# A change to a kernel

A Trainium2 kernel in Tile. Each change is traced through the code before it is run; then its result is given, and at the end why.

## The inputs

From the reference program:

~~~python
D_MODEL = 1024
BATCH = 1
SEQ = 2048
DEPTH = 1
CHUNK = 64
N_LEFT_CHUNKS = 8
A_HEADS = 8
A_HEAD_DIM = 64
A_WIDTH = A_HEADS * A_HEAD_DIM
REL_CLIP = 128
R_HEADS = 8
R_KEY_DIM = 64
R_VAL_DIM = 128
R_QK_WIDTH = R_HEADS * R_KEY_DIM
R_V_WIDTH = R_HEADS * R_VAL_DIM
ROPE_BASE = 10000.0
NORM_EPS = 1e-6
GN_EPS = 1e-5
NEG_INF = -1e30
IN_SPLITS = (A_WIDTH, A_WIDTH, A_WIDTH, A_WIDTH, R_QK_WIDTH, R_QK_WIDTH, R_V_WIDTH, R_V_WIDTH, D_MODEL, D_MODEL)
IN_WIDTH = 4 * A_WIDTH + 2 * R_QK_WIDTH + 2 * R_V_WIDTH + 2 * D_MODEL
kernel_name = "hybrid_chunk_attn_retention_gated"
_drawn_inputs = setup_inputs
def setup_inputs(seed: int = 0) -> dict:
    key = jax.random.key(seed)
    ks = jax.random.split(key, 10)
    x = jax.random.normal(ks[0], (BATCH, SEQ, D_MODEL), jnp.float32)
    norm_gain = 1.0 + 0.01 * jax.random.normal(ks[1], (DEPTH, D_MODEL), jnp.float32)
    w_in = jax.random.normal(ks[2], (DEPTH, D_MODEL, IN_WIDTH), jnp.float32) * D_MODEL ** -0.5
    rel_bias = 0.5 * jax.random.normal(ks[3], (DEPTH, A_HEADS, 2 * REL_CLIP + 1), jnp.float32)
    gn_gain = 1.0 + 0.01 * jax.random.normal(ks[4], (DEPTH, R_V_WIDTH), jnp.float32)
    w_out_attn = jax.random.normal(ks[5], (DEPTH, A_WIDTH, D_MODEL), jnp.float32) * A_WIDTH ** -0.5
    w_out_ret = jax.random.normal(ks[6], (DEPTH, R_V_WIDTH, D_MODEL), jnp.float32) * R_V_WIDTH ** -0.5
    w_out = jax.random.normal(ks[7], (DEPTH, D_MODEL, D_MODEL), jnp.float32) * D_MODEL ** -0.5
    final_gain = 1.0 + 0.01 * jax.random.normal(ks[8], (D_MODEL,), jnp.float32)
    return {"x": x, "norm_gain": norm_gain, "w_in": w_in, "rel_bias": rel_bias,
            "gn_gain": gn_gain, "w_out_attn": w_out_attn, "w_out_ret": w_out_ret,
            "w_out": w_out, "final_gain": final_gain}
def setup_inputs(seed=0):
    import zlib
    import numpy as np
    out = dict(_drawn_inputs(seed))
    spreads = {}
    factors = {'norm_gain': 7.951, 'rel_bias': 5.108, 'gn_gain': 8.0, 'final_gain': 5.996}
    for name, (base, spread) in spreads.items():
        noise = np.random.default_rng([zlib.crc32(name.encode()), seed]).standard_normal(out[name].shape)
        drawn = base * np.exp(spread * noise) if base else spread * noise
        out[name] = __import__('jax').numpy.asarray(drawn.astype(out[name].dtype))
    for name, factor in factors.items():
        out[name] = (out[name] * factor).astype(out[name].dtype)
    return out
~~~

## The kernel

This version passes the check below. Parts that the changes do not touch are left out, as marked.

~~~python
from collections import deque
from contextlib import ExitStack
import numpy as np
import concourse.bass as bass
import concourse.tile as tile
from concourse import mybir
from concourse._compat import with_exitstack
from concourse.masks import make_identity
F32 = mybir.dt.float32
F32R = mybir.dt.float32r
BF16 = mybir.dt.bfloat16
I32 = mybir.dt.int32
# ... lines 13 to 17 left out
P = 128
SEQ = 2048
DM = 1024
CHUNK = 64
HEADS = 8
HD = 64
DV = 128
B = 512
NB = SEQ // B
T = 256
WIN = 640
ROPE_BASE = 10000.0
NORM_EPS = 1e-6
GN_EPS = 1e-5
MASK = 1e30
RSQRT_MAGIC = 1597463007.0
C_QA, C_KA, C_VA, C_GA = 0, 512, 1024, 1536
C_QR, C_KR, C_VR, C_GR = 2048, 2560, 3072, 4096
C_MA, C_MR = 5120, 6144
ORDERS = {"p": (0, 4, 1, 2, 3, 5, 6), "g": (0, 1, 3, 2, 4, 5, 6)}
ORDERS["h"] = (0, 5, 1, 2, 4, 3, 6)
ORDERS["f"] = LAST = (0, 3, 1, 2, 4, 5, 6)
ORDERS["s"], ORDERS["o"], ORDERS["l"] = (0, 4, 3, 1, 2, 5, 6), (0, 4, 1, 2, 3, 5, 6), (0, 4, 1, 2, 5, 6, 3)
AHEAD = 3
PARTS = 8
RAWS = 3
# ... lines 44 to 50 stand in the diff
PR_BUFS = 4
ATT_FILLS = (1.0, 1.0)
PV_LAG = 3
RET_FILLS = (1.9, 2.2)
# ... lines 55 to 60 stand in the diff
ONE = 31
@with_exitstack
def hybrid_kernel(
    ctx: ExitStack,
    tc: tile.TileContext,
    x: bass.AP,
    norm_gain: bass.AP,
    w_in: bass.AP,
    rel_rev: bass.AP,
    gn_gain: bass.AP,
    w_out_attn: bass.AP,
    w_out_ret: bass.AP,
    w_out: bass.AP,
    final_gain: bass.AP,
    rot_k: bass.AP,
    rot_q: bass.AP,
    dmask: bass.AP,
    kdecay: bass.AP,
    onehot: bass.AP,
    out: bass.AP,
):
    nc = tc.nc
    gammas = [1.0 - 2.0 ** (-5.0 - h) for h in range(HEADS)]
    const = ctx.enter_context(tc.tile_pool(name="const", bufs=1))
    res = ctx.enter_context(tc.tile_pool(name="res", bufs=1))
    wp = ctx.enter_context(tc.tile_pool(name="wp", bufs=1))
    small = ctx.enter_context(tc.tile_pool(name="small", bufs=4))
    ps_acc = ctx.enter_context(tc.tile_pool(name="ps_acc", bufs=4, space=PSUM))
    dram = ctx.enter_context(tc.tile_pool(name="dram", bufs=1, space=DRAM))
    phase = [None]
    epool, xpool = [None], [None]
# ... lines 92 to 95 left out
    def C(name, dt=F32):
        return wp.tile([P, 512], dt, tag="c", bufs=CS, name=name)
    def E(name, dt=F32, shape=(P, 512)):
        return epool[0].tile(list(shape), dt, tag="e", name=name)
    def TR(name):
        return xpool[0].tile([P, 512], F32, tag="tr", name=name)
    def D(name, shape, dt=F32):
        return dram.tile(list(shape), dt, name=name)
    def open_phase(name, e_bufs, tr_bufs=0):
        st = ExitStack()
        phase[0] = st
        epool[0] = st.enter_context(tc.tile_pool(name=f"e_{name}", bufs=e_bufs, reuse_waits="tile"))
        if tr_bufs:
            xpool[0] = st.enter_context(
                tc.tile_pool(name=f"tr_{name}", bufs=tr_bufs, space=PSUM, reuse_waits="tile")
# ... lines 111 to 157 left out
    def rsqrt(v, y, tmp, hv):
# ... lines 159 to 163 left out
        if v.shape[-1] == 1:
# ... lines 165 to 168 left out
        for _ in range(3):
# ... lines 170 to 172 left out
    def split(dst_h, dst_l, src, eng=None):
        act.copy(dst_h, src)
        (eng or dve).tensor_tensor(dst_l, src, r32(dst_h), ALU.subtract)
    PRODUCTS = [(0, "b11", "x"), (4, "t2", "y"), (5, "t3", "v"), (1, "b21", "x"),
                (3, "t1", "z"), (2, "t4", "w"), (6, "b22", "z")]
# ... lines 178 to 187 left out
    def later(n, fn):
        order[0] += 1
        deferred.append((steps[0] + n, order[0], fn, free[0]))
        deferred.sort(key=lambda e: e[:2])
    def emit(at=0):
        _, _, fn, was = deferred.pop(at)
# ... lines 194 to 196 left out
    def put(lag, dst, src):
        later(lag, lambda: dma(dst, src))
    def soon(n, fn):
        later(n, fn) if ahead[0] else fn()
    def flush():
        while at := [n for n, e in enumerate(deferred) if not e[3]]:
            emit(at[0])
    class Chunk:
        def __init__(self, job, c):
            self.job, self.c = job, c
            self.raw, self.parts, self.b = None, {}, None
            self.ps, self.started, self.done, self.got = {}, set(), set(), {}
        def load(self, js=None):
            self.raw = self.raw or []
            for j in range(self.job.kh) if js is None else js:
                raw = wp.tile([P, 4, T], F32, tag="raw", bufs=RAWS, name=f"raw_{self.job.name}_{self.c}_{j}")
                (dma if self.job.resident else act.dma_start)(raw, self.job.stream(self.c, j))
                self.raw.append(raw)
        def half(self, j, c):
            if self.job.paired[self.c]:
                return self.raw[j].rearrange("p k (i h c) -> p k h i c", i=4, h=2)[:, :, c]
            return self.raw[j][:, :, c * P:(c + 1) * P]
        def shaped(self, t):
            return t.rearrange("p k (i c) -> p k i c", i=4) if self.job.paired[self.c] else t
        def make(self, key, src, eng):
            name = f"{self.job.name}_{self.c}_{key}"
            ws = [wp.tile([P, 4, P], F32R, tag="p", bufs=PARTS, name=f"w{i}_{name}") for i in "hl"]
            wh, wl = (self.shaped(w) for w in ws)
            act.copy(wh, src)
            soon(LO_LAG if strict[0] else 0, lambda: eng.tensor_tensor(wl, src, r32(wh), ALU.subtract))
# ... lines 227 to 242 left out
    SUMS_OF = (("t1", "b12", "b11"), ("t2", "b22", "t1"), ("t3", "b12", "b22"), ("t4", "b21", "t2"))
    SUM_AT = {
        "p": {0: ("t1", "t2"), 4: ("t3",), 3: ("t4",)},
        "g": {0: ("t1", "t2"), 2: ("t3",), 6: ("t4",)},
        "f": {0: ("t1", "t2"), 2: ("t3",), 6: ("t4",)},
        "first": {0: ("t1",), 3: ("t2",), 2: ("t3",), 5: ("t4",)},
        "second": {1: ("t1", "t2"), 2: ("t3",), 5: ("t4",)},
        "s": {0: ("t1",), 3: ("t2",), 1: ("t3",), 2: ("t4",)},
        "o": {0: ("t1", "t2"), 4: ("t3",), 3: ("t4",)},
        "l": {0: ("t1", "t2"), 4: ("t3",), 2: ("t4",)},
        "h": {0: ("t1", "t2", "t3"), 5: ("t4",)},
        "loose": {0: ("t1", "t2", "t3"), 3: ("t4",)},
    }
    class Strassen(Chunk):
# ... lines 257 to 259 left out
        def sum(self, dst, one, two, ring=None):
            b = self.b
            if dst in b:
                return
            name = f"{dst}_{self.job.name}_{self.c}"
            t = wp.tile([P, 4, P], F32, tag="t", bufs=SUMS, name=name) if ring is None else \
                ring(name).rearrange("p (k c) -> p k c", k=4)
            b[dst] = self.shaped(t)
            pool.tensor_tensor(b[dst], b[one], b[two], ALU.subtract)
        def before(self):
# ... lines 270 to 272 left out
            for k, q in enumerate(((1, 1), (1, 0), (0, 1), (0, 0)) if last else ((0, 0), (1, 1), (1, 0), (0, 1))):
                later(1 + 3 * k, lambda q=q: load(q))
        def sums(self, n):
            if self.b is None and len(self.raw or ()) == 2:
                self.b = {f"b{j + 1}{c + 1}": self.half(j, c) for j in range(2) for c in range(2)}
            for s in SUMS_OF:
                if s[0] in SUM_AT[self.job.orders[self.c] if strict[0] else "loose"].get(n, ()):
                    early = (self.c >= self.job.front or self.c == 0 and s[0] != "t4") and (
                        self.job.orders[self.c] != "h" or s[0] != "t3")
                    self.sum(*s, None if early else E)
        def prepare(self, n):
            self.sums(n)
            for s in SUMS_OF:
                if s[0] == PRODUCTS[n][1]:
                    self.sum(*s)
            late = pool if n in self.job.lo_pool else dve
            self.make(n, self.b[PRODUCTS[n][1]], late)
# ... lines 290 to 297 left out
        def gather(self, n):
# ... lines 299 to 305 left out
            elif n == 1:
                dve.tensor_tensor(self.u2, ps["y"], self.u2, ALU.add)
            elif n == 2:
                self.u3 = C(f"u3_{name}")
                dve.tensor_tensor(self.u3, ps["v"], self.u2, ALU.add)
            elif n == 3:
                self.epilogue(0, 0, ps["x"], True)
            elif n == 6:
                dve.tensor_tensor(self.u2, ps["z"], self.u2, ALU.add)
                self.epilogue(0, 1, self.u2, False)
            if n in (2, 4) and {2, 4} <= done:
                c22 = C(f"c22_{name}")
                dve.tensor_tensor(c22, ps["z"], self.u3, ALU.add)
                self.epilogue(1, 1, c22, False)
            if n in (2, 4, 5) and {2, 4, 5} <= done:
                dve.tensor_tensor(self.u3, ps["w"], self.u3, ALU.add)
                self.epilogue(1, 0, self.u3, False)
    class Side(Strassen):
        def __init__(self, job, c, a):
            super().__init__(job, c)
            self.a, self.tag = a, f"_{a}"
        def bank(self, name):
            if name not in self.ps:
                self.ps[name] = ACC(f"ps_{self.job.name}_{self.c}_{name}_{self.a}")
            return self.ps[name]
        def epilogue(self, i, j, src, ps):
            self.job.epilogue(self.c, i, j, src, ps, self.a)
    class Rows(Strassen):
        def __init__(self, job, c):
            super().__init__(job, c)
            self.sides = [Side(job, c, a) for a in range(2)]
# ... lines 337 to 386 stand in the diff
            wh, wl = (
                wp.tile([P, 4, P], F32R, tag="p", bufs=PARTS, name=f"w{i}_{name}")
                .rearrange("p k c -> p (k c)").rearrange("p (k c) -> p k c", k=2)
                for i in "hl"
            )
# ... lines 392 to 397 stand in the diff
            wh, wl = self.parts.pop(at)
            for side in self.sides:
                o = side.bank(bank)
                first = bank not in side.started and kk == 0
                for k in range(2):
                    for t in range(2):
                        tok = slice((2 * side.a + t) * P, (2 * side.a + t + 1) * P)
                        rh, rl = (R[m][i][:, 2 * kk + k, tok] for i in range(2))
                        for q, (r, w) in enumerate(((rh, wh), (rh, wl), (rl, wh))):
                            pe.matmul(
                                o[:, t * T:(t + 1) * T], r, w[:, k, :],
                                start=first and k + t + q == 0, stop=kk == 1 and k + t + q == 4,
                                skip_group_check=True,
                            )
                    if k == 0:
                        yield True
                if kk:
                    side.started.add(bank)
                    side.gather(n)
                if side.a == 0:
                    yield True
    class Plain(Chunk):
        def at(self, n):
            kh = self.job.kh
            return n // (2 * kh), n // kh % 2, n % kh
        def prepare(self, n):
            c, i, j = self.at(n)
            if i == 0:
                self.make((c, j), self.half(j, c), dve)
# ... lines 427 to 437 left out
    class Front(Chunk):
        def prepare(self, n):
# ... lines 440 to 446 left out
            dve.tensor_tensor(ws[1], src, r32(ws[0]), ALU.subtract)
# ... lines 448 to 454 left out
    class Job:
        def __init__(self, name, n, stream, epilogue, lo_pool=(), kh=2, resident=None, before=None, front=0, rows=()):
# ... lines 457 to 459 left out
            self.when = 0 if not resident else 2 * (kh - 1)
            self.lead = 1 if not resident else kh
            kind = lambda c: Plain if resident else Front if name == "p0" and c < front else \
                Rows if c in rows else Strassen
            self.chunks = [kind(c)(self, c) for c in range(n)]
            per = range(4 * kh) if resident else ORDERS[name[0]]
# ... lines 466 to 476 left out
            seq = [(c, k) for c in range(front, n) for k in (
                per if resident else ORDERS[self.orders[c]] if c not in rows else
                [(m, kk) for m in ORDERS["g"] for kk in range(2)])]
            if front:
                seq[:0] = [(c, n) for n in LAST for c in range(front)] if name == "p1" else [
                    (c, (i, j, h)) for i in range(2) for j in range(2) for c in range(front) for h in range(2)
                ]
                if name == "p1":
                    seq[1], seq[2] = seq[2], seq[1]
            self.seq = [(self.chunks[c], n) for c, n in seq]
            self.size = 4 * len(self.seq)
    ready = [0]
    seq = []
    def prime(n):
        while ready[0] < min(n, len(seq)):
            _, ch, k = seq[ready[0]]
            ch.prepare(k)
            ready[0] += 1
            if ahead[0] and strict[0] and ready[0] + 1 < len(seq):
                _, ch, k = seq[ready[0] + 1]
                if isinstance(ch, Strassen):
                    ch.sums(k)
    def dense(jobs):
        chunks = [ch for job in jobs for ch in job.chunks]
        following = dict(zip(chunks, chunks[1:]))
        starts = [k for k, (job, ch, n) in enumerate(seq) if isinstance(ch, Plain) and ch.at(n)[2] == 0]
        count, begins = {}, {}
# ... lines 504 to 510 stand in the diff
                sooner.pop(begins[ch] - lead)
        two_.raw, three.raw = [], []
        at = begins[one]
        sooner[at - 9], sooner[at - 6] = (one, [0]), (one, [1])
        first_out = jobs[-1].chunks[0]
        at = begins[first_out]
        for lead in RAW_LEADS:
            sooner.pop(at - lead)
        sooner[at - 8], sooner[at - 5] = (first_out, [0]), (first_out, [1])
        operands = {begins[ch] - 2: ch for ch in begins if ch.job.before}
        for at, (job, ch, n) in enumerate(seq):
            free[0] = job.name[0] == "g"
            count[ch] = count.get(ch, 0) + 1
            if at in sooner:
                ch2, js = sooner[at]
                if ch2.raw is None or js[0]:
                    len(ch2.raw or ()) == js[0] and ch2.load(js)
            if count[ch] == job.when + 1 and ch in following and following[ch].raw is None:
                following[ch].load()
            prime(at + ahead[0] + 1)
            while starts and starts[0] <= at + job.lead:
                _, ch2, n2 = seq[starts.pop(0)]
                ch2.before(n2)
            if at in operands:
                operands[at].before()
            for _ in ch.product(n):
                yield True
                free[0] = job.name[0] == "g"
            for fn in hooks.get((job.name, ch.c, n), ()):
                fn()
            yield True
    def step():
        steps[0] += 1
        while deferred and deferred[0][0] <= steps[0]:
            emit()
        going = next(stream[0], None) is not None
        free[0] = False
        while deferred and not going:
            emit()
        return going
    def fill(n):
        credit[0] += n
        while credit[0] >= 1.0 and steps[0] < limit[0] and step():
            credit[0] -= 1.0
        credit[0] = min(credit[0], 1.0)
    def run_to(n):
        while steps[0] < n and step():
            pass
# ... lines 559 to 566 left out
    def start_up():
        nc.scalar.dma_start(ng, norm_gain.rearrange("o (k p) -> p (o k)", p=P))
        act.mul(ng, ng, DM ** 0.5)
        ch = jobs[0].chunks[:2]
        xa, xb = ([[E(f"x{i}_{t}_{f}") for f in range(2)] for t in range(4)] for i in "ab")
        junks = [C(f"junk_{k}") for k in range(2)]
        raws = [wp.tile([P, 4, T], F32, tag="raw", bufs=RAWS, name=f"raw_f{n}") for n in range(3)]
        for c in jobs[0].chunks[:3]:
            c.raw = []
        left, right = slice(0, P), slice(P, T)
        ch[0].b = {"b11": raws[0][:, :, left], "b12": raws[0][:, :, right],
                   "b21": raws[1][:, :, left], "b22": raws[1][:, :, right]}
        ch[1].b = {"b11": raws[2][:, :, left], "b12": raws[2][:, :, right]}
# ... lines 580 to 582 left out
        def quarter(c, key):
            j, h = int(key[1]) - 1, int(key[2]) - 1
            dma(ch[c].b[key], w_cols(w_in, jobs[0].cols[c], 2, j)[:, :, h * P:(h + 1) * P])
        ss = {i: small.tile([P, 4, 2], F32, tag="ss", bufs=2, name=f"ss_{i}") for i in "ab"}
        nn = {i: [small.tile([P, 4], F32, tag=f"n{v}", bufs=2, name=f"n{v}_{i}") for v in range(4)] for i in "ab"}
        def squares(xs, i, t, on_dve=False):
            for f in range(2):
                junk = junks[on_dve].bitcast(BF16)[:, 512 * f:512 * f + 512]
                if on_dve:
                    dve.tensor_tensor_reduce(
                        junk, xs[t][f], xs[t][f], 1.0, 0.0, ALU.mult, ALU.add, ss[i][:, t, f:f + 1]
                    )
                else:
                    act.activation(junk, xs[t][f], AF.Square, accum_out=ss[i][:, t, f:f + 1])
        def chain(i, t0, t1):
            deviation(ss[i][:, t0:t1], *(n[:, t0:t1] for n in nn[i]))
        def scale(xs, i, t, f, on_act=False):
            r = nn[i][0][:, t:t + 1]
            if on_act:
                act.mul(xs[t][f], xs[t][f], r)
            else:
                dve.tensor_scalar(xs[t][f], xs[t][f], r, None, ALU.mult)
        def turn(ps, k, xs, f, ts=range(4)):
            for t in ts:
                pe.transpose(ps[:, t * P:(t + 1) * P], xs[t][f][:, k * P:(k + 1) * P], ident)
        def hi(m, k, ps, g):
            act.activation(R[m][0][:, k, :], ps, AF.Copy, scale=ng[:, g:g + 1])
        def lo(m, k, ps, g):
# ... lines 611 to 618 stand in the diff
            quarter(c, "b11")
            quarter(c, "b12")
        rows(xb, B, 0)
        rows(xb, B, 1)
        for c in range(2):
            quarter(c, "b21")
            quarter(c, "b22")
            rows(xb, B, 2 + c)
        ps = [TR(f"pa0_{k}") for k in range(4)]
        for t0 in (0, 2):
            for t in (t0, t0 + 1):
                squares(xa, "a", t)
            if t0:
                prime(1)
            chain("a", t0, t0 + 2)
            for t in (t0, t0 + 1):
                scale(xa, "a", t, 0, t == 3)
            for k in range(4):
                turn(ps[k], k, xa, 0, (t0, t0 + 1))
            if not t0:
                for t in (0, 1):
                    scale(xa, "a", t, 1)
        squares(xb, "b", 0)
# ... lines 642 to 649 left out
        a11 = [E(f"a11_{k}") for k in range(4)]
        for k in range(4):
            act.activation(a11[k], ps[k], AF.Copy, scale=ng[:, k:k + 1])
# ... lines 653 to 657 left out
        squares(xb, "b", 2, True)
        squares(xb, "b", 3)
        chain("b", 0, 4)
        for k in range(4):
            hi(1, k, ps[k], 4 + k)
            lo(1, k, ps[k], 4 + k)
        prime(6)
        a12 = [E(f"a12_{k}") for k in range(4)]
        run_to(16)
        for f in (0, 1):
            for t in range(4):
                scale(xb, "b", t, f, t % 2)
        prime(8)
        for k in range(4):
            act.activation(a12[k], ps[k], AF.Copy, scale=ng[:, 4 + k:5 + k])
        run_to(24)
        ps = [TR(f"p21_{k}") for k in range(4)]
        for k in range(4):
            turn(ps[k], k, xb, 0)
        for k in range(4):
            hi(6, k, ps[k], k)
            lo(6, k, ps[k], k)
            if k == 1:
# ... lines 681 to 687 stand in the diff
        run_to(36)
        ps = [TR(f"p22_{k}") for k in range(4)]
        for k in range(4):
            turn(ps[k], k, xb, 1)
        for k in range(4):
# ... lines 693 to 699 stand in the diff
        for k in range(4):
            dve.scalar_tensor_tensor(s1[k], ps[k], ng[:, 4 + k:5 + k], a21[k], ALU.mult, ALU.add)
            to_parts(4, k, s2[k])
        run_to(52)
        prime(17)
        for k in range(4):
            to_parts(5, k, s3[k])
        run_to(56)
        prime(18)
        for k in range(2):
            to_parts(6, k, s4[k])
        run_to(60)
        for k in range(2, 4):
            to_parts(6, k, s4[k])
        run_to(64)
        prime(19)
        for k in range(4):
            to_parts(3, k, s1[k])
    def second_half(at):
        ss = small.tile([P, 8, 2], F32, tag="ss8", bufs=1, name="ss8")
        rs = small.tile([P, 8], F32, tag="rs8", bufs=1, name="rs8")
        def norm(t):
            xs = [E(f"xn_{t}_{f}") for f in range(2)]
# ... lines 723 to 728 left out
        def chain():
            tiny = TR("tiny")
            y = tiny[:, 0:8]
            tmp, v = (small.tile([P, 8], F32, tag=f"{n}8", bufs=1, name=f"{n}8") for n in "tv")
# ... lines 733 to 736 left out
        def piece(k):
            tiles = {}
            def fetch(i, f):
                a = tiles[i, f] = E(f"xs_{k}_{i}_{f}", shape=(P, 4, P))
# ... lines 741 to 757 left out
            def first():
                s1 = tiles["s1"] = E(f"s1_{k}")
                pool.tensor_tensor(s1, tiles[1, 0], tiles[1, 1], ALU.add)
                store(2, tiles[1, 1], 2)
                store(3, s1, 4)
            def second():
                a11 = tiles[0, 0]
                s2 = tiles["s2"] = E(f"s2_{k}")
                dve.tensor_tensor(s2, tiles["s1"], a11, ALU.subtract)
                dve.tensor_tensor(tiles[1, 0], tiles[1, 0], a11, ALU.subtract)
                store(0, a11, 2)
                store(4, s2, 4)
                store(5, tiles[1, 0], 4)
            def third():
                a12 = tiles[0, 1]
                s4 = E(f"s4_{k}")
                pool.tensor_tensor(s4, a12, tiles["s2"], ALU.subtract)
                store(1, a12, 2)
                store(6, s4, 4)
# ... lines 777 to 785 left out
    def refill(m, k, src, lag, low=None):
# ... lines 787 to 789 left out
        later(lag + 2, lambda: (low or dve).tensor_tensor(wl, r32(wl), r32(wh), ALU.subtract))
    def reload(n):
        m, at = PRODUCTS[n][0], LAST.index(n)
# ... lines 793 to 795 left out
    def w_cols(w, col, n, j):
        rows = w.shape[1] // n
        return w[0, rows * j:rows * j + rows, col:col + T].rearrange("(k p) f -> p k f", p=P)
    def w_stream(w, cols, n=2):
        def stream(c, j):
            return w_cols(w, cols[c], n, j)
# ... lines 802 to 804 left out
    def two(name, shape=(P, 512)):
        return [E(f"{n}_{name}", F32R, shape) for n in "hl"]
    def ep_qa(cc, b, j, src, ps):
        p = 2 * cc + j
        def go():
            qh, ql = two(f"qa_{b}_{p}")
            act.mul(qh, src, -0.125)
            def rest():
                dve.scalar_tensor_tensor(ql, src, -0.125, r32(qh), ALU.mult, ALU.subtract)
# ... lines 814 to 817 left out
    def ep_ka(cc, b, j, src, ps):
        p = 2 * cc + j
        def go():
            kh, kl = two(f"ka_{b}_{p}")
            act.copy(kh, src)
            def rest():
                dve.tensor_tensor(kl, src, r32(kh), ALU.subtract)
# ... lines 825 to 835 left out
    def ep_va(cc, b, j, src, ps, a):
        parts = src.rearrange("p (t q u d) -> p q u t d", t=2, q=2, u=2)
        vt = []
        def high(q):
            vt.append(E(f"vat_{b}_{a}_{j}_{q}", F32R, (P, 2, 2, P)))
            act.copy(vt[q][:, :, :, 0:HD], parts[:, q])
        def low(q):
            dve.tensor_tensor(vt[q][:, :, :, HD:P], parts[:, q], r32(vt[q][:, :, :, 0:HD]), ALU.subtract)
            for u in range(2):
                dst = vascr[4 * j + 2 * q + u][b][:, T * a:T * a + T]
                put(PUT, r32(dst), r32(vt[q][:, u]).rearrange("p t c -> p (t c)"))
# ... lines 847 to 853 left out
        for t, src in zip(tables[kind, cc, b], two_):
            dma(t, src[:, b * B:(b + 1) * B])
    firsts = {}
    def ep_rotated(kind):
        def epilogue(cc, b, j, src, ps):
# ... lines 859 to 866 left out
            ts = [E(f"t{n}_{nm}") for n in range(2)]
            def cross(n):
                dve.tensor_tensor(ts[n], xs[1 - n], s, ALU.mult)
            def own(n):
                dve.tensor_tensor(xs[n], xs[n], c, ALU.mult)
            def both(n):
                dve.tensor_tensor(xs[n], xs[n], ts[n], ALU.add if n else ALU.subtract)
            late = 0 if b % 2 else ROT_LATE
            for n in range(2):
                later(late + 1 + n, lambda n=n: cross(n))
                later(late + 3 + 2 * n, lambda n=n: own(n))
                later(late + 4 + 2 * n, lambda n=n: both(n))
            (keys if kind == "k" else queries)(cc, b, xs, nm, late)
        return epilogue
    def parted(xs, nm, at, eng, dst):
        ws = {}
        def high(n):
            ws[n] = two(f"{nm}_{n}")
            act.copy(ws[n][0], xs[n])
        def low(n):
            eng.tensor_tensor(ws[n][1], xs[n], r32(ws[n][0]), ALU.subtract)
            for i in range(2):
                put(PUT, dst(i, n), halves(ws[n][i]))
# ... lines 890 to 892 left out
    def queries(cc, b, xs, nm, late):
        parted(xs, nm, late + 9, dve, lambda i, h: r32(qrscr[cc][b][:, :, :, h, i]).rearrange("u i c t -> (i c) u t"))
    def keys(cc, b, xs, nm, late):
        parted(xs, nm, late + 9, pool, lambda i, h: r32(krscr[cc][b][:, i, :, :, h]).rearrange("u i c t -> (i c) u t"))
        def turn(u):
# ... lines 898 to 904 left out
            def high(n):
                kt.append(E(f"kdt_{nm}_{u}_{n}", F32R, (P, 2, 2, P)))
                act.copy(kt[n][:, :, :, 0:HD], pk[:, 2 * n:2 * n + 2])
            def low(n):
                dve.tensor_tensor(
                    kt[n][:, :, :, HD:P], pk[:, 2 * n:2 * n + 2], r32(kt[n][:, :, :, 0:HD]), ALU.subtract
# ... lines 911 to 915 left out
        for u in range(2):
            later(late + 15 + 4 * u, lambda u=u: turn(u))
    def ep_vr(cc, b, j, src, ps, a):
# ... lines 919 to 922 left out
        def centred():
            sm = small.tile([P, 4], F32, tag="vsum", name=f"vsum_{nm}")
            vv.append(E(f"vrt_{nm}", shape=(P, 4, DV)))
# ... lines 926 to 929 left out
        def high():
            vv.extend(two(f"vr_{nm}", (P, 4, DV)))
            act.copy(vv[1], vv[0])
        def low():
            pool.tensor_tensor(vv[2], vv[0], r32(vv[1]), ALU.subtract)
# ... lines 935 to 940 left out
    def ep_gate(dst, silu):
        def epilogue(cc, b, j, src, ps):
# ... lines 943 to 952 left out
            put(8, dst[2 * cc + j][b], g)
        return epilogue
    def projection(name, s, kinds, lo_pool=(), front=0):
        rows = [c for c, (col, _, _) in enumerate(kinds) if col in (C_VA, C_VR)]
        cols = [col + (2 * T if c in rows else T) * cc for c, (col, _, cc) in enumerate(kinds)]
        def epilogue(c, i, j, src, ps, *a):
            kinds[c][1](kinds[c][2], 2 * s + i, j, src, ps, *a)
        for c, (col, _, cc) in enumerate(kinds):
# ... lines 961 to 964 left out
        job = Job(name, len(kinds), w_stream(w_in, cols), epilogue, lo_pool, front=front, rows=rows)
        job.cols = cols
        job.paired = [col in (C_KR, C_QR) for col, _, _ in kinds]
# ... lines 968 to 981 left out
    def finish_yr(h, b, m, lead, hold=0):
# ... lines 983 to 988 left out
        later(lead, gated)
        later(lead + 2, lambda: pool.tensor_tensor(a, a, r, ALU.mult))
        if m is None:
            put(lead + 8, yrscr[h], a)
            return
        wh, wl = (w[:, h % 4, :] for w in R[m])
        at = max(lead + 5, hold - steps[0])
        later(at, lambda: act.copy(wh, a))
        later(at + 2, lambda: dve.tensor_tensor(wl, a, r32(wh), ALU.subtract))
# ... lines 998 to 1028 left out
    def fill_wo(k):
# ... lines 1030 to 1034 left out
        s2, s3, s4 = (E(f"ws{n}_{k}") for n in (2, 3, 4))
        wo[4, k], wo[5, k], wo[2, k], wo[6, k] = s2, s3, a[1, 1], s4
        def place(m, t, eng):
            later(1, lambda: act.copy(R[m][0][:, k, :], t))
            later(3, lambda: eng.tensor_tensor(R[m][1][:, k, :], t, r32(R[m][0][:, k, :]), ALU.subtract))
        def sums():
            dve.tensor_tensor(s3, a[1, 0], a[0, 0], ALU.subtract)
            place(0, a[0, 0], pool)
            dve.tensor_tensor(s2, s3, a[1, 1], ALU.add)
        def rest():
            pool.tensor_tensor(s4, a[0, 1], s2, ALU.subtract)
# ... lines 1046 to 1048 left out
        later(10, sums)
        later(13, rest)
    def place_wo(m, first, every):
        for k in range(4):
            def low(k=k):
                eng = pool if k == 2 else dve
                eng.tensor_tensor(R[m][1][:, k, :], wo[m, k], r32(R[m][0][:, k, :]), ALU.subtract)
# ... lines 1056 to 1069 left out
    def ep_out(c, i, j, src, ps):
        t = 2 * c + j
        xr, fg = jobs[-1].chunks[c].got.pop((i, j))
        if c not in rows_out:
            rows_out[c] = ({}, small.tile([P, 2, 2], F32, tag="fs", bufs=3, name=f"fs_{c}"))
        tiles, fs = rows_out[c]
# ... lines 1076 to 1085 left out
        def finish():
            if not tiny:
                tiny.append(TR("tiny"))
            y = tiny[0][:, 0:2]
            r, tmp, v = (small.tile([P, 2], F32, tag=f"f{n}", bufs=2, name=f"f{n}_{c}") for n in "rtv")
# ... lines 1091 to 1098 left out
            def scaled(j, f):
# ... lines 1100 to 1104 left out
                dst = out[0, (2 * c + j) * P:(2 * c + j + 1) * P, 512 * f:512 * f + 512]
                if last and not f:
                    act.dma_start(dst, a)
                else:
                    put(4, dst, a)
# ... lines 1110 to 1116 left out
    def attention(s, sbp, ps_wide):
# ... lines 1118 to 1128 left out
        def load_q(h, b, un):
            q = E(f"qa_{h}_{b}_{un}", F32R, (P, 2, T))
            rows = qascr[h // 2][b][64 * (h % 2):64 * (h % 2) + 64, un]
            for half in range(2):
                dma(r32(q[64 * half:64 * half + 64]), r32(rows))
# ... lines 1134 to 1137 left out
        def load_bias(h):
            row = escr[h]
            bt = sbp.tile([P, WIN], F32, tag="bt", bufs=2, name=f"bt_{h}")
# ... lines 1141 to 1155 left out
        def soft(h, b, un, a):
# ... lines 1157 to 1175 left out
            pr = sbp.tile([P, WIN], F32, tag="pr", bufs=PR_BUFS, name=f"pr_{nm}")
# ... lines 1177 to 1192 left out
        def weighted(h, b, un, pr2):
# ... lines 1194 to 1197 left out
            for gr in range(nk // 2):
                js = [2 * gr + 1, 2 * gr] if gr in (0, nk // 2 - 1) else [2 * gr, 2 * gr + 1]
                tp = ACC(f"tp_{h}_{b}_{un}_{gr}")
                ok, none, parts = [], [], []
                for n, j in enumerate(js):
                    for a in range(2):
                        c = (2 * n + a) * P
                        if lo[a] <= j < hi[a]:
# ... lines 1206 to 1208 left out
                            ok.append(c)
                        else:
                            none.append(c)
                c0, c1 = ok[0], ok[-1] + P
                assert c1 - c0 == len(ok) * P
                def part(which, gr=gr, tp=tp, none=none, parts=parts, c0=c0, c1=c1):
                    t = E(f"pt{which}_{h}_{b}_{un}_{gr}", F32R)
                    parts.append(t)
# ... lines 1217 to 1220 left out
                    else:
                        dve.tensor_tensor(t[:, c0:c1], tp[:, c0:c1], r32(parts[0][:, c0:c1]), ALU.subtract)
                def product(gr=gr, js=js, parts=parts):
                    for n, j in enumerate(js):
                        k = 2 * un + j if b > 0 else j + 4
                        v4 = vts[h, b - 1 + k // 4][:, k % 4, :]
                        for i, t in enumerate(parts):
# ... lines 1228 to 1254 left out
        for m in range(len(units) + 1):
            if m < len(units):
                h, b, un = units[m]
                if m + 1 < len(units):
                    h2, b2, un2 = units[m + 1]
                    load_q(h2, b2, un2)
                    if un2 == 0:
                        if s and b2 == 2:
                            load_k(h2, 1)
                        load_k(h2, b2)
# ... lines 1265 to 1276 left out
                prs[m].append(soft(h, b, un, 1))
# ... lines 1278 to 1282 left out
    def retention(s, ps_ret):
        RET_FILL = RET_FILLS[s]
        ssq = ps_ret.tile([32, 512], F32, tag="ssq", bufs=1, name="ssq")
        state = epool[0].tile([HD, 2, DV], F32, tag="state", bufs=1, name="state")
        sstks = {}
        todo = [(p, st) for p in range(4) for st in range(4 * s, 4 * s + 4)]
        tiles, values, dms = {}, {}, {}
        begun = [False]
        def load_scored(p, st):
# ... lines 1292 to 1301 left out
            for i in range(2):
                q = E(f"qr_{nm}_{i}", F32R, (P, 2, T))
                for half in range(2):
                    dma(
                        r32(q[64 * half:64 * half + 64]),
                        r32(qrscr[cc][b][un, 2 * (p % 2) + i]).rearrange("c h n t -> (c h) n t"),
                    )
                qs.append(q)
            tiles[p, st] = ks, qs
        def load_valued(p, st):
# ... lines 1312 to 1316 left out
            for t in range(2):
                v = E(f"vr_{nm}_{t}", F32R, (P, 2, 2, DV))
                dma(r32(v), r32(vrscr[p][b][:, 2 * un + t]))
                vs.append(v)
            values[p, st] = vs, kd.rearrange("p i (t c) -> p i t c", t=2)
        def load_state(p, st):
            if st == 4:
                dma(state.rearrange("p i c -> p (i c)"), stscr[p])
                sstk = epool[0].tile([P, 2, DV], F32R, tag="sstk", bufs=2, name=f"sstk_{p}_{st}")
                dma(r32(sstk).rearrange("p i c -> p (i c)"), r32(skscr[p]))
                sstks[p, 4] = sstk
        def load_mask(p, i):
            dms.setdefault(p, []).append(E(f"dm_{p}_{i}")[:, 0:T + P])
            dma(dms[p][i], dmask[2 * p + i])
        def scores(p, st, i):
            nm = f"{p}_{st}_{i}"
            ks, qs = tiles[p, st]
            sp = ps_ret.tile([P, 512], F32, tag="sr", bufs=2, name=f"sr_{nm}")[:, 0:T + P]
            for kk in range(2):
                o = sp[:, kk * T:T + kk * P]
                kcol = ks[:, i, kk * P:(kk + 1) * P]
                pe.matmul(o, kcol, qs[i][:, 0, kk * P:], start=True, stop=False)
                pe.matmul(o, kcol, qs[i][:, 1, kk * P:], start=False, stop=True)
# ... lines 1340 to 1344 left out
            def high(sm):
                got.append(E(f"sh_{nm}", F32R)[:, 0:T + P])
                act.copy(got[0], sm)
                later(2, lambda: low(sm))
            def low(sm):
                got.append(E(f"sl_{nm}", F32R)[:, 0:T + P])
                pool.tensor_tensor(got[1], sm, r32(got[0]), ALU.subtract)
            later(1, masked)
            return got
        def update(p, st):
            vs, kd = values[p, st]
            kv = ACC(f"kv_{p}_{st}")
            for i in range(2):
                for kk in range(2):
                    pe.matmul(
                        kv[:, i * 256:(i + 1) * 256], kd[:, i, kk, :], vs[kk][:, :, i, :],
                        start=(kk == 0), stop=(kk == 1),
                    )
            kvv = kv.rearrange("p (i c) -> p i c", i=2)
            def added():
                if st == 0:
                    dve.tensor_copy(state, kvv[0:64, :, 0:DV])
                for i in range(2 if st else 0):
                    dve.scalar_tensor_tensor(
                        state[:, i, :], state[:, i, :], float(gammas[2 * p + i] ** T), kvv[0:64, i, 0:DV],
                        ALU.mult, ALU.add,
                    )
                dve.tensor_tensor(state, kvv[0:64, :, DV:2 * DV], state, ALU.add)
                dve.tensor_tensor(state, kvv[64:128, :, 0:DV], state, ALU.add)
                dve.tensor_tensor(state, kvv[64:128, :, DV:2 * DV], state, ALU.add)
                sstk = epool[0].tile([P, 2, DV], F32R, tag="sstk", bufs=2, name=f"sstk_{p}_{st}")
                sstks[p, st + 1] = sstk
                if st == 3:
                    put(2, stscr[p], state.rearrange("p i c -> p (i c)"))
                later(3, lambda: high(sstk))
            def high(sstk):
                act.copy(sstk[0:64], state)
                later(1, lambda: low(sstk))
            def low(sstk):
                dve.tensor_tensor(sstk[64:128], state, r32(sstk[0:64]), ALU.subtract)
                if st == 3:
                    put(3, r32(skscr[p]), r32(sstk).rearrange("p i c -> p (i c)"))
            later(1, added)
# ... lines 1388 to 1390 left out
        def output(p, st, i, parts, ops):
# ... lines 1392 to 1399 left out
            for kk in range(2):
                vh, vl = (vs[kk][:, n, i, :] for n in range(2))
                c = slice(kk * T, T + kk * P)
                ok = o[:, kk * P:]
                for n, (v, t) in enumerate(((vh, sh), (vh, sl), (vl, sh))):
                    pe.matmul(ok, v, t[:, c], start=(st == 0 and kk == 0 and n == 0), stop=(n == 2),
                              skip_group_check=bool(kk))
        def evacuate(p, st, ops):
# ... lines 1408 to 1421 left out
            def high(o2):
                got.append(E(f"o2h_{nm}", F32R))
                act.copy(got[0], o2)
                later(2, lambda: low(o2))
            def low(o2):
                got.append(E(f"o2l_{nm}", F32R))
                pool.tensor_tensor(got[1], o2, r32(got[0]), ALU.subtract)
            later(1, out_)
            def sums():
                sure(lambda: len(got) == 2)
                for i in range(2):
                    r = 8 * b + 2 * p + i
                    for n, t in enumerate(got):
                        pe.matmul(
                            ssq[:, un * T:(un + 1) * T], ohr[:, ONE - r:ONE - r + 32],
                            t[:, i * T:(i + 1) * T],
                            start=not begun[0], stop=(p == 3 and st == 4 * s + 3 and i == 1 and n == 1),
                            skip_group_check=True,
                        )
                        begun[0] = True
            return sums
# ... lines 1443 to 1449 left out
        items = [(p, st, i) for p, st in todo for i in range(2)]
        fill(13)
        parts = {items[0]: scores(*items[0])}
        fill(RET_FILL)
        parts[items[1]] = scores(*items[1])
        fill(RET_FILL * 2)
        for n, (p, st, i) in enumerate(items):
            m = n // 2
            if i == 0:
                ops = ps_ret.tile([P, 512], F32, tag="o", bufs=1, name=f"o_{p}_{st}")
                if st < 7:
                    update(p, st)
# ... lines 1462 to 1470 left out
            if n + 2 < len(items):
                parts[items[n + 2]] = scores(*items[n + 2])
# ... lines 1473 to 1485 left out
        for _ in range(3):
# ... lines 1487 to 1491 left out
        chain.append(lambda: dma(rsscr[s], y))
        for n, fn in enumerate(chain):
            later(1 + n, fn)
        fill(len(chain))
    st = open_phase("proj0", E_PROJ, 4)
# ... lines 1497 to 1504 left out
    for s in range(2):
        jobs.append(Job(f"ba{s}", 4, w_stream(w_out_attn, [T * c for c in range(4)], 1), ep_ba(s),
                        kh=1, resident=RYA[s], before=before_ba(s)))
    for s in range(2):
        jobs.append(Job(f"br{s}", 4, w_stream(w_out_ret, [T * c for c in range(4)]), ep_br(s),
                        resident=RYR[s], before=before_br(s)))
    jobs.append(Job("out", 8, mx_stream, ep_out, (2, 5), before=before_out))
    end, at = {}, 0
# ... lines 1513 to 1515 left out
    def hook(name, c, n, fn):
        hooks.setdefault((name, c, n), []).append(fn)
# ... lines 1518 to 1531 left out
    seq.extend((job, ch, n) for job in jobs for ch, n in job.seq)
    for j in (jobs[0], jobs[2]):
        for i in range(2):
            hook(j.name, i, 1 if j is jobs[2] else (0, 1, 1), lambda j=j, i=i: j.chunks[2].load([i]))
    start_up()
    ahead[0] = AHEAD
    def tables_():
        oh = E("oh", shape=(P, NOH))
        ext = E("ext", shape=(HEADS, 257))
        row = E("row", shape=(HEADS, 511))
# ... lines 1542 to 1553 left out
    def heads(s):
        st = open_phase(f"att{s}", E_ATT)
        with tc.tile_pool(name=f"sbp{s}", bufs=1, reuse_waits="tile") as sbp:
            with tc.tile_pool(name=f"ps_wide{s}", bufs=1, space=PSUM, reuse_waits="tile") as ps_wide:
# ... lines 1558 to 1561 left out
        with tc.tile_pool(name=f"ps_ret{s}", bufs=1, space=PSUM, reuse_waits="tile") as ps_ret:
# ... lines 1563 to 1573 left out
    st = open_phase("proj1", E_PROJ, 4)
    ch = jobs[2].chunks[1]
    ch.b = {}
    for key in ("b11", "b12", "b21", "b22"):
        ch.b[key] = E(f"{key}_p1", shape=(P, 4, P))
        j, h = int(key[1]) - 1, int(key[2]) - 1
        dma(ch.b[key], w_cols(w_in, jobs[2].cols[1], 2, j)[:, :, h * P:(h + 1) * P])
# ... lines 1581 to 1592 left out
    for s, (first, every, of) in enumerate((YR_0, YR_1)):
        for n, (i, h) in enumerate((i, h) for i in range(1 - s, 2) for h in range(HEADS)):
# ... lines 1595 to 1599 left out
    while step():
        pass
    st.close()
def _constants():
    half = HD // 2
    inv = np.power(np.float32(ROPE_BASE), -np.arange(half, dtype=np.float32) / np.float32(half))
# ... lines 1606 to 1612 left out
    gq, gk = (np.repeat(g.reshape(2, 4, 1, SEQ), half, axis=2).reshape(2, P, SEQ) for g in (gq, gk))
# ... lines 1614 to 1628 left out
_INS = ["x", "norm_gain", "w_in", "rel_rev", "gn_gain", "w_out_attn", "w_out_ret", "w_out",
        "final_gain", "rot_k", "rot_q", "dmask", "kdecay", "onehot"]
def kernel(**inputs):
    import concourse.bacc as bacc
    from concourse.bass_utils import run_bass_kernel_spmd
    given = {k: np.asarray(v) for k, v in inputs.items()}
    given["rel_rev"] = given.pop("rel_bias")[0, :, ::-1]
    given.update(_constants())
    nc = bacc.Bacc("TRN2", target_bir_lowering=False, num_devices=1)
    arrays, args = {}, []
    for name in _INS:
        a = np.ascontiguousarray(given[name])
        arrays[f"in_{name}_dram"] = a
        args.append(
            nc.dram_tensor(f"in_{name}_dram", a.shape, mybir.dt.from_np(a.dtype), kind="ExternalInput").ap()
        )
    args.append(nc.dram_tensor("out_0_dram", (1, SEQ, DM), F32, kind="ExternalOutput").ap())
# ... lines 1646 to 1649 left out
~~~

## The check

Each version is built for the chip and then run in the instruction-level simulator with its race detector on. The run must end, and the outputs must be finite and agree with the reference within bounds. A version can fail by a data race, a semaphore race, a deadlock, NaN or inf, wrong values, a read of memory that it has not written, or a refusal by the build. The simulator fills memory that was never written with NaN and refuses most reads of bytes that still belong to an earlier tile. Tile gives a tile its slot at its first write; tiles of one tag take their slots in the order in which the code first writes them, while other ready work may be reordered; a deadlock over slots is found when the kernel is built.

## Change 1, to the kernel above

~~~diff
--- before.py
+++ after.py
@@ -44,7 +44,7 @@
 SUMS = 3
 LO_LAG = 4
 CS = 6
-E_PROJ = 23
+E_PROJ = 19
 E_ATT = 16
 E_RET = 22
 E_MRG = 23
@@ -55,6 +55,7 @@
 ROT_LATE = 10
 PUT = 6
 RAW_LEADS = (9, 8)
+ROW_LEADS = (8, 7, 6, 5)
 TR_LATER = 16
 YR_0 = (2, 10, 1)
 YR_1 = (102, 15, 2)
@@ -337,50 +338,30 @@
             self.b = {}
         def load(self, js=None):
             self.raw = self.raw or []
-            for j in range(2) if js is None else js:
-                for h in range(2):
-                    src = w_cols(w_in, self.job.cols[self.c] + T * h, 2, j)
-                    name = f"raw_{self.job.name}_{self.c}_{j}{h}"
-                    if j == 0:
-                        raw = wp.tile([P, 4, T], F32, tag="raw", bufs=RAWS, name=name)
-                        act.dma_start(raw, src)
-                        bs = [raw[:, 2 * kk:2 * kk + 2] for kk in range(2)]
-                    else:
-                        bs = [E(f"{name}_{kk}", shape=(P, 2, T)) for kk in range(2)]
-                        for kk in range(2):
-                            act.dma_start(bs[kk], src[:, 2 * kk:2 * kk + 2])
-                    self.b[f"b{j + 1}{h + 1}"] = bs
-                self.raw.append(j)
-        def made(self, dst, one, two, into=None):
-            if dst in self.b:
-                return
-            name = f"{dst}_{self.job.name}_{self.c}"
-            if into:
-                ts = self.b[into]
-            elif dst == "t1":
-                ts = [
-                    wp.tile([P, 4, P], F32, tag="t", bufs=SUMS, name=f"{name}_{kk}")
-                    .rearrange("p k c -> p (k c)").rearrange("p (k c) -> p k c", k=2)
-                    for kk in range(2)
-                ]
+            for j in range(4) if js is None else js:
+                k, h = ((0, 1), (0, 0), (1, 1), (1, 0))[j]
+                name = f"raw_{self.job.name}_{self.c}_{k}{h}"
+                if k:
+                    raw = epool[0].tile([P, 4, T], F32, tag="late", bufs=2, name=name)
+                else:
+                    raw = wp.tile([P, 4, T], F32, tag="raw", bufs=RAWS, name=name)
+                act.dma_start(raw, w_cols(w_in, self.job.cols[self.c] + T * h, 2, k))
+                self.b[f"b{k + 1}{h + 1}"] = [raw[:, 2 * kk:2 * kk + 2] for kk in range(2)]
+                self.raw.append(raw)
+        SUMS_AFTER = {1: ("t1", "t2", 0), 2: ("t1", "t2", 1), 3: ("t3", 0), 4: ("t3", 1), 6: ("t4", 0), 7: ("t4", 1)}
+        def made(self, dst, kk):
+            one, two = {s[0]: s[1:] for s in SUMS_OF}[dst]
+            into = {"t1": "b11", "t3": "b12", "t4": "b21"}
+            if dst == "t2":
+                t = wp.tile([P, 4, P], F32, tag="t", bufs=SUMS, name=f"t2_{self.job.name}_{self.c}_{kk}")
+                t = t.rearrange("p k c -> p (k c)").rearrange("p (k c) -> p k c", k=2)
             else:
-                ts = [E(f"{name}_{kk}", shape=(P, 2, T)) for kk in range(2)]
-            for kk in range(2):
-                pool.tensor_tensor(ts[kk], self.b[one][kk], self.b[two][kk], ALU.subtract)
-            self.b[dst] = ts
+                t = self.b[into[dst]][kk]
+            pool.tensor_tensor(t, self.b[one][kk], self.b[two][kk], ALU.subtract)
+            self.b.setdefault(dst, []).append(t)
         def sums(self, at):
-            n, kk = at
-            if kk:
-                return
-            if n == 0:
-                self.made("t1", "b12", "b11")
-                self.made("t2", "b22", "t1")
-            elif n == 3:
-                self.made("t3", "b12", "b22", "b12")
-            elif n == 4:
-                self.made("t4", "b21", "t2", "b21")
+            pass
         def prepare(self, at):
-            self.sums(at)
             n, kk = at
             src = self.b[PRODUCTS[n][1]][kk]
             name = f"{self.job.name}_{self.c}_{n}_{kk}"
@@ -392,6 +373,9 @@
             act.copy(wh, src)
             soon(LO_LAG, lambda: dve.tensor_tensor(wl, src, r32(wh), ALU.subtract))
             self.parts[at] = wh, wl
+            *dsts, half = self.SUMS_AFTER.get(2 * ORDERS["g"].index(n) + kk, (0,))
+            for dst in dsts:
+                self.made(dst, half)
         def product(self, at):
             n, kk = at
             m, _, bank = PRODUCTS[n]
@@ -504,7 +488,8 @@
         for at, (job, ch, n) in enumerate(seq):
             if isinstance(ch, Strassen):
                 begins.setdefault(ch, at)
-        sooner = {at - lead: (ch, [j]) for ch, at in begins.items() for j, lead in enumerate(RAW_LEADS)}
+        sooner = {at - lead: (ch, [j]) for ch, at in begins.items()
+                  for j, lead in enumerate(ROW_LEADS if isinstance(ch, Rows) else RAW_LEADS)}
         one, two_, three = jobs[2].chunks[:3]
         for ch in (one, two_, three):
             for lead in RAW_LEADS:
@@ -611,8 +596,8 @@
             dve.scalar_tensor_tensor(
                 R[m][1][:, k, :], ps, ng[:, g:g + 1], r32(R[m][0][:, k, :]), ALU.mult, ALU.subtract
             )
-        for i in range(2):
-            ch[1].b[f"b2{i + 1}"] = E(f"b2{i + 1}", shape=(P, 4, P))
+        lower = epool[0].tile([P, 4, T], F32, tag="late", bufs=2, name="lower")
+        ch[1].b.update({"b21": lower[:, :, left], "b22": lower[:, :, right]})
         for t in range(4):
             rows(xa, 0, t)
         for c in range(2):
@@ -681,7 +666,7 @@
                 run_to(28)
         run_to(32)
         a21 = [E(f"a21_{k}") for k in range(4)]
-        s3 = [E(f"s3_{k}") for k in range(4)]
+        s3 = a11
         for k in range(4):
             act.activation(a21[k], ps[k], AF.Copy, scale=ng[:, k:k + 1])
             dve.scalar_tensor_tensor(s3[k], ps[k], ng[:, k:k + 1], a11[k], ALU.mult, ALU.subtract)
@@ -693,7 +678,7 @@
             hi(2, k, ps[k], 4 + k)
             lo(2, k, ps[k], 4 + k)
         run_to(48)
-        s2, s1, s4 = a11, a21, a12
+        s2, s1, s4 = [E(f"s2_{k}") for k in range(4)], a21, a12
         for k in range(4):
             dve.scalar_tensor_tensor(s2[k], ps[k], ng[:, 4 + k:5 + k], s3[k], ALU.mult, ALU.add)
             pool.tensor_tensor(s4[k], a12[k], s2[k], ALU.subtract)
~~~

### Trace

1. Hunks in order.
- `E_PROJ` 23 to 19: tag "e", 2 KiB slots, projection phases only.
- `ROW_LEADS = (8, 7, 6, 5)`: new constant.
- `Rows.load`: four DMAs of [P,4,T]. j = 0, 1 go to tag "raw" (b12, b11); j = 2, 3 go to the new tag "late", bufs=2 (b22, b21).
- `Rows.made`: one half per call. t1, t3 and t4 overwrite b11, b12 and b21; t2 takes tag "t". `sums` becomes empty.
- `Rows.prepare`: calls `made` after its own copy.
- `sooner`: four lead positions for a Rows chunk.
- `start_up`: `lower` in "late" replaces two E tiles; `s3 = a11`; s2 becomes new E tiles.

2. Space. "late" holds 2 x 4 x 256 x 4 = 8192 bytes per partition. The E ring gives up 4 x 512 x 4 = 8192 bytes. Projection phases are unchanged in size. Rows are the C_VA and C_VR columns; the printed E_ATT and E_RET values stay. The size closes exactly.

3. Does an in-place sum destroy an operand still to be split? `ORDERS["g"]` is (0,1,3,2,4,5,6), so positions 2*index+kk use: 0,1 b11; 2,3 t2; 4,5 b21; 6,7 t3; 8,9 t1; 10,11 t4; 12,13 b22. The low half is `soon(LO_LAG, ...)`, due 4 steps later. A Rows entry yields three times in `product` and once in `dense`, so 4 steps. `step` emits due work before `next(stream[0], None)`. With position 0 prepared at step S, its low is emitted at the start of S+4, and position 1 is prepared later in that same step. Only then does `SUMS_AFTER[1]` write t1 half 0 over b11[0]. For half 1, position 1's low is emitted before position 2 is prepared, and the sum follows that. If `ahead[0]` is 0, the low is immediate. Tile then orders each later write after the earlier reads. Closed.

4. Are all sums made before use, from the right values?
- After position 1: t1[0] = b12[0]-b11[0], t2[0] = b22[0]-t1[0]; position 2 reads t2[0].
- After 2: the second halves; position 3 reads t2[1].
- After 3 and 4: t3 over b12, whose other reader, t1, is already made for both halves; positions 6 and 7 read it.
- After 6 and 7: t4 = b21-t2 over b21, whose lows from positions 4 and 5 are already out; positions 10 and 11 read it.
- Positions 8 and 9 read t1; 12 and 13 read untouched b22.

`setdefault(dst, []).append(t)` is called for half 0 then half 1, so the indices agree. `(0,)` unpacks to no dsts. The operands come from `SUMS_OF`, the same pairs as before. Closed.

5. Shapes and engines. `raw[:, 2 * kk:2 * kk + 2]` is [P,2,256], and the t2 rearrangement is [P,2,256]. The Pool subtraction uses SBUF only, which the Trainium skill's GPSIMD page allows. Its in-place output covers exactly its input, element for element, with no shifted overlap. Each core reads and writes its own partitions. Legal.

6. Are loads before reads? `prime(at+ahead[0]+1)` with ahead 3 prepares index a at entry a-3. The loads are at a-8 to a-5. The guard `len(ch2.raw or ()) == js[0]` sees lengths 0, 1, 2, 3 as `self.raw.append(raw)` runs once per j. Keys: a Strassen neighbour at a+14 uses a+5 and a+6; a previous one at a-7 uses a-16 and a-15; a second Rows at a+14 uses a+6 to a+9. None collide.

7. The pop: `for ch in (one, two_, three)` removes keys with RAW_LEADS. If `three` were a Rows chunk, begin-9 would not be a key. The kinds list for p1 is left out. The hooks `j.chunks[2].load([i])` for i = 0 and 1 load a two-part chunk, consistent with an ordinary Strassen chunk, but this is not proved by printed lines. It remains a risk of refusal while the kernel is traced.

8. Slots of "raw" and "late". b12 is last read by position 7's low at entry a+5; b11, now t1, by position 9's low at a+7. A following chunk asks for raw at a+5 or a+6; three slots allow it to progress. Two Rows in a row: the second's b22 is wanted at a+8 while the first's b22 and b21 both have work ahead (positions 11 to 13). Is this a cycle? Those positions need only "p" slots and already made data, nothing from the new late tile, so they can be scheduled while the DMA waits for its slot. No cycle. In "t", t2 holds two of three slots from a-1 to about a+4, whereas t1 held two until a+7. That is lighter.

9. `lower`: `ch[1].b.update` runs on the dict assigned above. `quarter(1, "b21")` and `quarter(1, "b22")` each write [P,4,128], left and right, covering the tile. Front reads it through the same kind of strided view as `raws[1][:, :, left]`. The first Rows loads need two late slots, one of them possibly waiting for Front's last read, which needs no Rows tile. Closed.

10. `s3 = a11`. `s3[k] = ps*ng - a11[k]` overwrites a11 in place. Is the old a11 read afterwards? The printed lines next use s3 in `s2[k] = ps*ng + s3[k]`, then `to_parts(5, k, s3[k])`. Earlier s2 was stored in a11, so a11 was already dead by then. Now s2 has its own tiles, so s3 survives until after step 52. Values match.

11. E with 19 slots in `start_up`. xa and xb take 16. a11 comes after the f=0 transposes, which free 4 of xa: 16. a12 comes after xa's other half is freed: 16. At a21, xb's f=0 is freed: 4 xb + a11 + a12 + a21 = 16. At s2, xb is gone: s3 + s4 + s1 + s2 = 16. Three slots remain for epilogues; `ep_qa` and `ep_ka` take two each and drain by store. The old peak was 4 xb + a11 + a12 + a21 + s3 = 20 of 23, so the tightest point keeps its 3 spare. Other points fall from 5 or more spare to 3.

12. E elsewhere. Rows formerly held four b2 halves plus two t2 halves, 6 slots; now none. While Rows run, the rest has 19 against 17. Away from Rows it has 19 against 23. `ep_rotated` shows ts (2), split pairs (4) and kdt tiles (2 per turn), with xs and table lines left out. A circular wait would need 19 tiles all held for a later E tile. The second projection starts with 4 b tiles and a few sums, leaving about ten. Nothing printed reaches 19, but the total cannot be formed.

13. Weighing. No fault is met in the printed lines. The riskiest new access is t1 written over b11, closed by the emission of deferred work before `next(stream[0], None)` and a four-step entry matching `LO_LAG`. The remaining doubts are a build deadlock in the shorter E ring around the rotated epilogues, and the pop of step 7 if the hidden kinds place Rows at chunk 2. The forecast is a pass.

Verdict before the run: it passes the check (chance of passing: 74 in 100).

### Result

The version deadlocked.

~~~text
DeadlockException: Deadlock detected!
Tile raw_p0_4_1_1232 (needed by I-1233, InstDMACopy from kernel.py::120) is waiting for a slot of tag 'raw' of pool 'wp' (bufs=3); all of that tag's slots are held by raw_p0_3_00_1040, raw_p0_3_01_1006, raw_p0_4_0_1230.
If the tiles on a line above must be live at the same time, raise bufs= for their tag or give some of them another tag.
  line 1631, in kernel: with tile.TileContext(nc) as tc:
~~~

## Trying a fix

Chunk 3 of p0 is a Rows chunk; `raw_p0_4_0_1230` and the tile needed by I-1233 are adjacent, so one `load()` made both. Step 8 took those requests for entries a+5 and a+6. But at entry a, chunk 3's first, `count[ch] == job.when + 1` holds and `following[ch].raw` is None, so chunk 4 loads whole. `raw_p0_4_0` takes the third slot. The change keeps t1 in `raw_p0_3_00` until position 9, while t3 is in `raw_p0_3_01` until position 7 as before, all traced behind that ACT DMA; likely ACT's queue order closes the cycle. The old code freed b11 after position 1. The request should follow the last reads of the tile whose slot it needs; raising RAWS would cost space. With consecutive Rows chunks, "late" slips alike: a+8 and a+9 precede position 11's low (a+9) and 13's (a+11).

~~~diff
--- before.py
+++ after.py
@@ -56,5 +56,5 @@
 PUT = 6
 RAW_LEADS = (9, 8)
-ROW_LEADS = (8, 7, 6, 5)
+ROW_LEADS = (8, 7, 5, 3)
 TR_LATER = 16
 YR_0 = (2, 10, 1)
@@ -511,5 +511,7 @@
                 if ch2.raw is None or js[0]:
                     len(ch2.raw or ()) == js[0] and ch2.load(js)
-            if count[ch] == job.when + 1 and ch in following and following[ch].raw is None:
+            if count[ch] == job.when + 1 and ch in following and following[ch].raw is None and not (
+                isinstance(ch, Rows) and following[ch] in begins
+            ):
                 following[ch].load()
             prime(at + ahead[0] + 1)
~~~

Chunk 4 now loads at a+5 and a+6. Position 7's low is emitted at the start of a+5, so `raw_p0_3_01` is free by then. A Rows successor asks for "late" at a+9 and a+11, each after the low that frees a slot, and still before its reads: b22 at begin-2, b21 at begin+1. No lead keys collide. The 19 E slots around the rotated epilogues, partly left out, remain the main doubt: a deadlock there may have been hidden. Chance of passing: 66 in 100.

The patched version passed the check.

The run confirms the guard in `dense`: the deadlock is gone, and the shorter E ring built. It was not run on a chip. The guard cures the fault, giving up the prefetch at a. The two hunks ran together, so the run does not show whether the `ROW_LEADS` hunk is needed: it delays the "late" loads of all Rows chunks, which the count above asks for only where two Rows chunks are neighbours, and the list that would show this is left out. Neither run shows what held the remaining reads of chunk 3 back; ACT's queue order stays an inference.

## Why change 1 failed

The deciding rule is in `dense`: in a job without `resident`, where `job.when` is 0, a chunk's first entry calls `following[ch].load()` whenever the next chunk's `raw` is still `None`, whatever `sooner` holds for later. Before the change this early load was protected: t1 went to tag "t", so b11's last reader, position 1's low part, was emitted by a-1, and a slot could come free before the second load.

On a chip. The build stops while the instructions are being ordered, so no program exists and nothing reaches a chip.

The trace in hindsight. Step 8 went wrong: "A following chunk asks for raw at a+5 or a+6; three slots allow it to progress." It placed the last reads of b12 and b11 correctly but compared them only with the `sooner` entries, though the other loader is printed in `dense`. Set against a load at a, the same reads leave four tiles for three slots.

For the loads of neighbouring chunks, step 6 checked only the `len(ch2.raw or ()) == js[0]` guard and the `sooner` keys, with the same gap. Step 13's "No fault is met in the printed lines" was therefore false as well.

Step 8's cycle test covered two successive Rows chunks and tag "late", not a Strassen chunk after a Rows chunk. Its a+8 for the second chunk's b22 was wrong too: the same call would have loaded all four tiles of that chunk at a, so a+8 and a+9 hold only with the guard, and step 6's a-8 to a-5 fails for a Rows chunk that follows another. Its ground, that the remaining positions do not need the new tile and can go ahead while the DMA waits, is no safe test: the remaining reads of b12 and b11 did not need chunk 4's tile either, and the build still deadlocked.

The doubts in steps 7 and 12, the pop and the shorter E ring, were not this failure, and the patched version got through with both unchanged.

To carry over. When a change makes a ring's tiles live longer, here by sums written in place, list every call that loads into that ring, fallback prefetches included, and compare the entry of each load with the last reads of the tiles it must displace.
